# A change to a kernel

A Trainium2 kernel in Tile. Each change is traced through the code before it is run; then its result is given, and at the end why.

## The inputs

From the reference program:

~~~python
D_MODEL = 2048
BATCH = 1
SEQ = 256
DEPTH = 2
HEAD_DIM = 128
MIX_WIDTH = D_MODEL
N_HEADS_A = MIX_WIDTH // (2 * HEAD_DIM)
N_HEADS_B = MIX_WIDTH // (2 * HEAD_DIM)
N_HEADS_C = MIX_WIDTH // HEAD_DIM
N_KV_C = N_HEADS_C // 4
GRID_W = 64
NA_ROW_WIN = 8
NA_COL_WIN = 16
DILATED_BRANCHES = ((128, 1), (512, 4), (2048, 16))
C_RADIUS = 128
BAND_BLOCK = 128
D_FF = 4 * D_MODEL
NORM_EPS = 1e-6
NEG_INF = -1e30
kernel_name = "hybrid_natten_dilated_swa_encoder"
_drawn_inputs = setup_inputs
def setup_inputs(seed: int = 0) -> dict:
    key = jax.random.key(seed)
    ks = jax.random.split(key, 13)
    n_even = (DEPTH + 1) // 2
    n_odd = DEPTH // 2
    d = D_MODEL
    w_even_in = 3 * (N_HEADS_A + N_HEADS_B) * HEAD_DIM
    w_odd_in = (N_HEADS_C + 2 * N_KV_C) * HEAD_DIM
    f32 = jnp.float32
    return {
        'x': jax.random.normal(ks[0], (BATCH, SEQ, d), f32),
        'attn_norm': 1.0 + 0.02 * jax.random.normal(ks[1], (DEPTH, d), f32),
        'mlp_norm': 1.0 + 0.02 * jax.random.normal(ks[2], (DEPTH, d), f32),
        'w_mlp_in': jax.random.normal(ks[3], (DEPTH, d, D_FF), f32) * d ** -0.5,
        'w_mlp_out': jax.random.normal(ks[4], (DEPTH, D_FF, d), f32) * D_FF ** -0.5,
        'even_w_in': jax.random.normal(ks[5], (n_even, d, w_even_in), f32) * d ** -0.5,
        'even_rpb': 0.5 * jax.random.normal(ks[6], (n_even, N_HEADS_A, 2 * NA_ROW_WIN - 1, 2 * NA_COL_WIN - 1), f32),
        'even_w_out': jax.random.normal(ks[7], (n_even, MIX_WIDTH, d), f32) * MIX_WIDTH ** -0.5,
        'odd_w_qkv': jax.random.normal(ks[8], (n_odd, d, w_odd_in), f32) * d ** -0.5,
        'odd_sink': jax.random.normal(ks[9], (n_odd, N_HEADS_C), f32),
        'odd_w_out': jax.random.normal(ks[10], (n_odd, MIX_WIDTH, d), f32) * MIX_WIDTH ** -0.5,
        'final_norm': 1.0 + 0.02 * jax.random.normal(ks[11], (d,), f32),
    }
def setup_inputs(seed=0):
    import zlib
    import numpy as np
    out = dict(_drawn_inputs(seed))
    spreads = {}
    factors = {'attn_norm': 5.169, 'odd_sink': 2.797, 'final_norm': 2.896}
    for name, (base, spread) in spreads.items():
        noise = np.random.default_rng([zlib.crc32(name.encode()), seed]).standard_normal(out[name].shape)
        drawn = base * np.exp(spread * noise) if base else spread * noise
        out[name] = __import__('jax').numpy.asarray(drawn.astype(out[name].dtype))
    for name, factor in factors.items():
        out[name] = (out[name] * factor).astype(out[name].dtype)
    return out
~~~

## The kernel

This version passes the check below.

~~~python
from contextlib import ExitStack
import concourse.bass as bass
import concourse.tile as tile
from concourse import mybir
from concourse.masks import make_identity
from concourse._compat import with_exitstack
F32 = mybir.dt.float32
F32R = mybir.dt.float32r
AF = mybir.ActivationFunctionType
ALU = mybir.AluOpType
AX = mybir.AxisListType
PSUM = bass.MemoryType.PSUM
P = 128
T = 256
D = 2048
KT = D // P
FF = 8192
NH = 16
NKV = 4
GRID = 64
NEG = -1e30
EPS = 1e-6
SCALE = 128.0 ** -0.5
TW = 384
def slopes(n):
    return [2.0 ** (-8.0 * (i + 1) / n) for i in range(n)]
@with_exitstack
def encoder(ctx: ExitStack, tc: tile.TileContext, a: dict, outT: bass.AP):
    nc = tc.nc
    const = ctx.enter_context(tc.tile_pool(name="const", bufs=1))
    raw = ctx.enter_context(tc.tile_pool(name="raw", bufs=3))
    whi = ctx.enter_context(tc.tile_pool(name="whi", bufs=5))
    wlo = ctx.enter_context(tc.tile_pool(name="wlo", bufs=5))
    work = ctx.enter_context(tc.tile_pool(name="work", bufs=3))
    norm = ctx.enter_context(tc.tile_pool(name="norm", bufs=1))
    acc_ps = ctx.enter_context(tc.tile_pool(name="acc_ps", bufs=3, space=PSUM))
    aux_ps = ctx.enter_context(tc.tile_pool(name="aux_ps", bufs=1, space=PSUM))
    xs = const.tile([P, KT, T], F32, name="xs")
    g = const.tile([P, 5, KT], F32, name="g")
    nc.scalar.dma_start(g, a["gains"])
    for i in range(4):
        nc.scalar.dma_start(xs[:, 4 * i:4 * i + 4, :], a["xT"][:, 4 * i:4 * i + 4, :])
    u = const.tile([P, KT, 2, T], F32R, name="u")
    tabs = const.tile([P, 3, TW], F32, name="tabs")
    nc.gpsimd.dma_start(tabs, a["tabs"])
    mask_a = const.tile([P, GRID], F32, name="mask_a")
    nc.gpsimd.dma_start(mask_a, a["mask_a"])
    sink = const.tile([P, NH], F32, name="sink")
    nc.gpsimd.dma_start(sink, a["sink"].partition_broadcast(P))
    ident = const.tile([P, P], F32, name="ident")
    make_identity(nc, ident)
    ones = const.tile([P, P], F32, name="ones")
    nc.vector.memset(ones, 1.0)
    ssq = const.tile([P, T], F32, name="ssq")
    rb = const.tile([P, T], F32, name="rb")
    rb2 = const.tile([P, T], F32, name="rb2")
    def load_unit(src, pieces=2):
        r = raw.tile([P, KT, P], F32, name="r")
        parts = []
        n = KT // pieces
        for i in range(pieces):
            s = slice(i * n, (i + 1) * n)
            if pieces > 2 or i == 0:
                d = s if pieces > 2 else slice(0, KT)
                nc.sync.dma_start(r[:, d, :], src[:, d, :])
            h = whi.tile([P, KT // 2, P], F32R, name="h")
            l = wlo.tile([P, KT // 2, P], F32R, name="l")
            nc.scalar.activation(h[:, :n, :], r[:, s, :], AF.Copy)
            nc.vector.tensor_sub(l[:, :n, :], r[:, s, :], h[:, :n, :].bitcast(F32))
            parts.append((h, l))
        return parts, n
    def unit_matmuls(ps, src, act, first=True, last=True, pieces=2):
        parts, n = load_unit(src, pieces)
        for k in range(KT):
            h, l = parts[k // n]
            nc.tensor.matmul(ps, h[:, k % n, :], act[:, k].rearrange("p a t -> p (a t)"),
                             start=first and k == 0, stop=False)
            nc.tensor.matmul(ps[:, :T], l[:, k % n, :], act[:, k, 0, :],
                             start=False, stop=last and k == KT - 1)
    def joined(ps):
        t = work.tile([P, T], F32, name="t")
        nc.scalar.activation(t, ps[:, T:], AF.Copy)
        z = work.tile([P, T], F32, name="z")
        nc.vector.tensor_add(z, ps[:, :T], t)
        return z
    def split(hi, lo, src):
        nc.scalar.activation(hi, src, AF.Copy)
        nc.vector.tensor_sub(lo, src, hi.bitcast(F32))
    def prepare(k, which, first=False):
        x = xs[:, k, :]
        if which < 4:
            nc.scalar.activation(u[:, k, 0, :], x, AF.Copy, scale=g[:, which, k:k + 1])
            nc.vector.scalar_tensor_tensor(u[:, k, 1, :], x, g[:, which, k:k + 1],
                                           u[:, k, 0, :].bitcast(F32), op0=ALU.mult, op1=ALU.subtract)
        if k == 0:
            nc.scalar.activation(ssq, x, AF.Square)
        else:
            sq = work.tile([P, T], F32, name="sq")
            nc.scalar.activation(sq, x, AF.Square)
            nc.vector.tensor_add(ssq, ssq, sq)
    def finish_norm(squared):
        ps = aux_ps.tile([P, 512], F32, name="m_ps", bufs=2)
        nc.tensor.matmul(ps[:, :T], ones, ssq, start=True, stop=True)
        v = norm.tile([P, T], F32, name="v")
        nc.vector.tensor_scalar(v, ps[:, :T], 1.0 / D, EPS, op0=ALU.mult, op1=ALU.add)
        r0 = norm.tile([P, T], F32, name="r0")
        nc.scalar.activation(r0, v, AF.Ln)
        nc.scalar.activation(r0, r0, AF.Exp, scale=-0.5)
        e = norm.tile([P, T], F32, name="e")
        nc.vector.scalar_tensor_tensor(e, r0, -0.5, r0, op0=ALU.mult, op1=ALU.mult)
        nc.vector.tensor_mul(e, e, v)
        nc.vector.scalar_tensor_tensor(rb, e, 1.5, r0, op0=ALU.add, op1=ALU.mult)
        if squared:
            nc.vector.tensor_mul(rb2, rb, rb)
    def projected(src, scale, pool, name, bufs, pieces=1):
        ps = acc_ps.tile([P, 2 * T], F32, name="acc")
        unit_matmuls(ps, src, u, pieces=pieces)
        z = joined(ps)
        nc.vector.scalar_tensor_tensor(z, z, scale, rb, op0=ALU.mult, op1=ALU.mult)
        return z
    def to_parts(z, pool, name, bufs):
        w = pool.tile([P, 2, T], F32R, name=name, bufs=bufs)
        split(w[:, 0, :], w[:, 1, :], z)
        return w
    def to_rows(z, pool, name, bufs):
        ps = aux_ps.tile([P, 512], F32, name="m_ps", bufs=2)
        for j in range(2):
            nc.tensor.transpose(ps[:, j * P:(j + 1) * P], z[:, j * P:(j + 1) * P], ident)
        w = pool.tile([P, 2, T], F32R, name=name, bufs=bufs)
        split(w[:, 0, :], w[:, 1, :], ps[:, :T])
        return w
    def attend(pool, o, head, q, k, v, biases, sink_col=None):
        s_ps = aux_ps.tile([P, 2, T], F32, name="s_ps", bufs=2)
        for i in range(2):
            qs = slice(i * P, (i + 1) * P)
            for n, (x, y) in enumerate(((0, 0), (0, 1), (1, 0))):
                nc.tensor.matmul(s_ps[:, i, :], q[:, x, qs], k[:, y, :], start=n == 0, stop=n == 2)
        s = pool.tile([P, 2, T], F32, name="s", bufs=2)
        st = pool.tile([P, 8], F32, name="st", bufs=4)
        for i in range(2):
            nc.vector.tensor_tensor_reduce(s[:, i, :], s_ps[:, i, :], biases[i], -1.0, 3e38,
                                           ALU.add, ALU.min, st[:, i:i + 1])
        nm, den = st[:, 0:2], st[:, 2:4]
        if sink_col is not None:
            nc.vector.tensor_scalar(nm, nm, sink_neg[:, head:head + 1], None, op0=ALU.min)
            nc.vector.tensor_scalar(st[:, 4:6], nm, sink_col, None, op0=ALU.add)
            nc.scalar.activation(st[:, 6:8], st[:, 4:6], AF.Exp)
        e = s
        for i in range(2):
            nc.scalar.activation(e[:, i, :], s[:, i, :], AF.Exp, bias=st[:, i:i + 1], scale=-1.0,
                                 accum_out=st[:, 2 + i:3 + i])
        if sink_col is not None:
            nc.vector.tensor_add(den, den, st[:, 6:8])
        rd = pool.tile([P, 2], F32, name="rd", bufs=4)
        nc.vector.reciprocal(rd, den)
        pn = e
        for i in range(2):
            nc.vector.tensor_scalar(pn[:, i, :], e[:, i, :], rd[:, i:i + 1], None, op0=ALU.mult)
        p_ps = aux_ps.tile([P, 2, T], F32, name="p_ps", bufs=1)
        for j in range(2):
            for i in range(2):
                nc.tensor.transpose(p_ps[:, j, i * P:(i + 1) * P], pn[:, i, j * P:(j + 1) * P], ident)
        pt = pool.tile([P, 2, 2, T], F32R, name="pt", bufs=2)
        split(pt[:, 0], pt[:, 1], p_ps)
        o_ps = aux_ps.tile([P, 512], F32, name="m_ps", bufs=2)
        n = 0
        for j in range(2):
            js = slice(j * P, (j + 1) * P)
            for x, y in ((0, 0), (0, 1), (1, 0)):
                nc.tensor.matmul(o_ps[:, :T], v[:, x, js], pt[:, y, j, :], start=n == 0, stop=n == 5)
                n += 1
        split(o[:, head, 0, :], o[:, head, 1, :], o_ps[:, :T])
    def add_to_residual(ps, c, scale=None):
        z = joined(ps)
        if scale is not None:
            nc.vector.tensor_mul(z, z, scale)
        nc.vector.tensor_add(xs[:, c, :], xs[:, c, :], z)
    def project_out(w, o, which):
        for c in range(KT):
            ps = acc_ps.tile([P, 2 * T], F32, name="acc")
            unit_matmuls(ps, w[c], o)
            add_to_residual(ps, c)
            prepare(c, which)
    def toeplitz(pool, slope, which):
        t = pool.tile([P, TW], F32, name="toep", bufs=2)
        nc.vector.scalar_tensor_tensor(t, tabs[:, 0, :], -slope, tabs[:, which, :], op0=ALU.mult, op1=ALU.add)
        return [t[:, P - P * i:P - P * i + T] for i in range(2)]
    def mlp(layer, which_next):
        with tc.tile_pool(name=f"mlp{layer}", bufs=1) as pool:
            for b in range(2):
                hid = pool.tile([P, 2 * KT, 2, T], F32R, name="hid")
                for j in range(2 * KT):
                    ps = acc_ps.tile([P, 2 * T], F32, name="acc")
                    unit_matmuls(ps, a["w_mlp_in"][layer, b * 2 * KT + j], u)
                    z = joined(ps)
                    nc.vector.scalar_tensor_tensor(z, z, 0.0, z, op0=ALU.max, op1=ALU.mult)
                    split(hid[:, j, 0, :], hid[:, j, 1, :], z)
                    if b == 0 and j == 0:
                        finish_norm(True)
                for c in range(KT):
                    ps = acc_ps.tile([P, 2 * T], F32, name="acc")
                    for half in range(2):
                        unit_matmuls(ps, a["w_mlp_out"][layer, b, c, half], hid[:, half * KT:(half + 1) * KT],
                                     first=half == 0, last=half == 1)
                    add_to_residual(ps, c, rb2)
                    if b == 1:
                        prepare(c, which_next)
    for k in range(KT):
        prepare(k, 0)
    with tc.tile_pool(name="attn0", bufs=1) as pool:
        o = pool.tile([P, NH, 2, T], F32R, name="o")
        rel = pool.tile([P, 8, 6, GRID], F32, name="rel")
        for h in range(8):
            rev = pool.tile([P, 6, GRID], F32, name="rev", bufs=2)
            for r in range(2):
                src = bass.AP(tensor=a["rpb"].tensor, offset=a["rpb"].offset + h * 465 + (5 - r) * 31 - 48,
                              ap=[[1, GRID], [31, 6], [1, GRID]])
                nc.gpsimd.dma_start(rev[r * GRID:(r + 1) * GRID], src)
            nc.gpsimd.tensor_tensor(rel[:, h], rev[:, :, ::-1],
                                    mask_a[:, None, :].to_broadcast([P, 6, GRID]), op=ALU.add)
        w = a["even_w_in"]
        sl = slopes(8)
        for h in range(NH):
            base = h if h < 8 else 24 + h - 8
            z = []
            for i, sc in enumerate((SCALE, 1.0, 1.0)):
                ps = acc_ps.tile([P, 2 * T], F32, name="acc")
                unit_matmuls(ps, w[base + 8 * i], u, pieces=4 if h == 0 and i < 2 else 2)
                if h == 0 and i == 0:
                    finish_norm(False)
                zz = joined(ps)
                nc.vector.scalar_tensor_tensor(zz, zz, sc, rb, op0=ALU.mult, op1=ALU.mult)
                if i == 0:
                    q = to_parts(zz, pool, "q", 2)
                elif i == 1:
                    k = to_parts(zz, pool, "k", 2)
                else:
                    v = to_rows(zz, pool, "v", 2)
            if h < 8:
                biases = [rel[:, h, 2 - 2 * i:6 - 2 * i, :].rearrange("p j c -> p (j c)") for i in range(2)]
            else:
                biases = toeplitz(pool, sl[h - 8], 1)
            attend(pool, o, h, q, k, v, biases)
        project_out(a["even_w_out"], o, 1)
    mlp(0, 2)
    with tc.tile_pool(name="attn1", bufs=1) as pool:
        o = pool.tile([P, NH, 2, T], F32R, name="o")
        sink_neg = pool.tile([P, NH], F32, name="sink_neg")
        nc.vector.tensor_scalar(sink_neg, sink, -1.0, None, op0=ALU.mult)
        w = a["odd_w_qkv"]
        sl = slopes(16)
        def head_rows(col, sc):
            ps = acc_ps.tile([P, 2 * T], F32, name="acc")
            unit_matmuls(ps, w[col], u)
            if col == NH:
                finish_norm(False)
            zz = joined(ps)
            nc.vector.scalar_tensor_tensor(zz, zz, sc, rb, op0=ALU.mult, op1=ALU.mult)
            return zz
        for kv in range(NKV):
            k = to_parts(head_rows(NH + kv, 1.0), pool, "k", 2)
            v = to_rows(head_rows(NH + NKV + kv, 1.0), pool, "v", 2)
            for h in range(4 * kv, 4 * kv + 4):
                q = to_parts(head_rows(h, SCALE), pool, "q", 2)
                attend(pool, o, h, q, k, v, toeplitz(pool, sl[h], 2), sink[:, h:h + 1])
        project_out(a["odd_w_out"], o, 3)
    mlp(1, 4)
    finish_norm(False)
    with tc.tile_pool(name="fin", bufs=1) as pool:
        y = pool.tile([P, KT, T], F32, name="y")
        for k in range(KT):
            nc.vector.scalar_tensor_tensor(y[:, k, :], xs[:, k, :], g[:, 4, k:k + 1], rb,
                                           op0=ALU.mult, op1=ALU.mult)
            if k % 4 == 3:
                nc.sync.dma_start(outT[:, k - 3:k + 1, :], y[:, k - 3:k + 1, :])
def _tables(np):
    d = np.abs(np.arange(P)[:, None] - np.arange(TW)[None, :] + P)
    count = (d <= 64).astype(np.int64) + (d % 4 == 0) + (d % 16 == 0)
    tabs = np.zeros((P, 3, TW), np.float32)
    tabs[:, 0] = d
    tabs[:, 1] = np.where(count > 0, np.log(np.maximum(count, 1)), NEG)
    tabs[:, 2] = np.where(d <= 128, 0.0, NEG)
    c = np.arange(P) % GRID
    start = np.clip(c - 8, 0, GRID - 16)
    col = np.arange(GRID)[None, :]
    inside = (col >= start[:, None]) & (col < start[:, None] + 16)
    return tabs, np.where(inside, 0.0, NEG).astype(np.float32)
def _units(np, w):
    k, n = w.shape
    return np.ascontiguousarray(w.reshape(k // P, P, n // P, P).transpose(2, 1, 0, 3))
def kernel(**inputs):
    import numpy as np
    import concourse.bacc as bacc
    from concourse.bass_utils import run_bass_kernel_spmd
    x = {k: np.asarray(v) for k, v in inputs.items()}
    tabs, mask_a = _tables(np)
    gains = np.concatenate([np.stack([x["attn_norm"][i], x["mlp_norm"][i]]) for i in range(2)]
                           + [x["final_norm"][None]])
    host = {
        "xT": x["x"][0].T.reshape(KT, P, T).transpose(1, 0, 2),
        "gains": gains.reshape(5, KT, P).transpose(2, 0, 1),
        "tabs": tabs,
        "mask_a": mask_a,
        "rpb": x["even_rpb"][0][:, :, ::-1],
        "sink": x["odd_sink"][0],
        "even_w_in": _units(np, x["even_w_in"][0]),
        "even_w_out": _units(np, x["even_w_out"][0]),
        "odd_w_qkv": _units(np, x["odd_w_qkv"][0]),
        "odd_w_out": _units(np, x["odd_w_out"][0]),
        "w_mlp_in": np.stack([_units(np, x["w_mlp_in"][i]) for i in range(2)]),
        "w_mlp_out": np.ascontiguousarray(
            x["w_mlp_out"].reshape(2, 2, 2, KT, P, KT, P).transpose(0, 1, 5, 2, 4, 3, 6)),
    }
    nc = bacc.Bacc("TRN2", target_bir_lowering=False, num_devices=1)
    arrays, args = {}, {}
    for name, v in host.items():
        v = np.ascontiguousarray(v)
        arrays[f"in_{name}"] = v
        args[name] = nc.dram_tensor(f"in_{name}", v.shape, mybir.dt.from_np(v.dtype), kind="ExternalInput").ap()
    outT = nc.dram_tensor("outT", (P, KT, T), F32, kind="ExternalOutput").ap()
    with tile.TileContext(nc) as tc:
        encoder(tc, args, outT)
    r = run_bass_kernel_spmd(nc, [arrays], core_ids=[0])
    got = r.results[0]["outT"]
    return np.ascontiguousarray(got.transpose(1, 0, 2).reshape(1, D, T).transpose(0, 2, 1))
~~~

## The check

Each version is built for the chip and then run in the instruction-level simulator with its race detector on. The run must end, and the outputs must be finite and agree with the reference within bounds. A version can fail by a data race, a semaphore race, a deadlock, NaN or inf, wrong values, a read of memory that it has not written, or a refusal by the build. The simulator fills memory that was never written with NaN and refuses most reads of bytes that still belong to an earlier tile. Tile gives a tile its slot at its first write; tiles of one tag take their slots in the order in which the code first writes them, while other ready work may be reordered; a deadlock over slots is found when the kernel is built.

## Change 1, to the kernel above

~~~diff
--- before.py
+++ after.py
@@ -2,7 +2,6 @@
 import concourse.bass as bass
 import concourse.tile as tile
 from concourse import mybir
-from concourse.masks import make_identity
 from concourse._compat import with_exitstack
 F32 = mybir.dt.float32
 F32R = mybir.dt.float32r
@@ -32,247 +31,416 @@
     whi = ctx.enter_context(tc.tile_pool(name="whi", bufs=5))
     wlo = ctx.enter_context(tc.tile_pool(name="wlo", bufs=5))
     work = ctx.enter_context(tc.tile_pool(name="work", bufs=3))
-    norm = ctx.enter_context(tc.tile_pool(name="norm", bufs=1))
     acc_ps = ctx.enter_context(tc.tile_pool(name="acc_ps", bufs=3, space=PSUM))
     aux_ps = ctx.enter_context(tc.tile_pool(name="aux_ps", bufs=1, space=PSUM))
     xs = const.tile([P, KT, T], F32, name="xs")
+    u = const.tile([P, KT, 2, T], F32R, name="u")
     g = const.tile([P, 5, KT], F32, name="g")
-    nc.scalar.dma_start(g, a["gains"])
-    for i in range(4):
-        nc.scalar.dma_start(xs[:, 4 * i:4 * i + 4, :], a["xT"][:, 4 * i:4 * i + 4, :])
-    u = const.tile([P, KT, 2, T], F32R, name="u")
     tabs = const.tile([P, 3, TW], F32, name="tabs")
-    nc.gpsimd.dma_start(tabs, a["tabs"])
     mask_a = const.tile([P, GRID], F32, name="mask_a")
-    nc.gpsimd.dma_start(mask_a, a["mask_a"])
     sink = const.tile([P, NH], F32, name="sink")
-    nc.gpsimd.dma_start(sink, a["sink"].partition_broadcast(P))
+    sink_neg = const.tile([P, NH], F32, name="sink_neg")
     ident = const.tile([P, P], F32, name="ident")
-    make_identity(nc, ident)
     ones = const.tile([P, P], F32, name="ones")
-    nc.vector.memset(ones, 1.0)
+    eps = const.tile([P, 1], F32, name="eps")
     ssq = const.tile([P, T], F32, name="ssq")
     rb = const.tile([P, T], F32, name="rb")
     rb2 = const.tile([P, T], F32, name="rb2")
-    def load_unit(src, pieces=2):
-        r = raw.tile([P, KT, P], F32, name="r")
+    rcol = const.tile([P, 2], F32, name="rcol")
+    warmed = const.tile([P, 1], F32, name="warmed")
+    nc.scalar.dma_start(g, a["gains"])
+    nc.vector.memset(eps, EPS)
+    nc.vector.memset(ones, 1.0)
+    def warm(func):
+        nc.scalar.activation(warmed, eps, func)
+    warm(AF.Sqrt)
+    AHEAD = 1
+    HALF = KT // 2
+    pending_src = []
+    loaded = []
+    def load_piece(r, src, lo, n):
+        h = whi.tile([P, HALF, P], F32R, name="h")
+        l = wlo.tile([P, HALF, P], F32R, name="l")
+        nc.scalar.activation(h[:, :n, :], r[:, lo:lo + n, :], AF.Copy)
+        nc.vector.tensor_sub(l[:, :n, :], r[:, lo:lo + n, :], h[:, :n, :].bitcast(F32))
+        return h, l
+    def take_unit():
+        while pending_src and len(loaded) <= AHEAD:
+            src = pending_src.pop(0)
+            r = raw.tile([P, KT, P], F32, name="r")
+            nc.sync.dma_start(r, src)
+            loaded.append([load_piece(r, src, i * HALF, HALF) for i in range(2)])
+        return loaded.pop(0)
+    now = [0]
+    tasks = []
+    def later(steps, fn):
+        tasks.append((now[0] + steps, len(tasks), fn))
+        tasks.sort(key=lambda t: t[0])
+    def run_due():
+        while tasks and tasks[0][0] <= now[0]:
+            tasks.pop(0)[2]()
+    def tick():
+        now[0] += 1
+        run_due()
+    def finish_tasks():
+        while tasks:
+            now[0] = max(now[0], tasks[0][0])
+            run_due()
+    def k_range(ps, parts, act, ks, first=True, last=True, summed=False):
+        for k in ks:
+            h, l = parts[k // HALF]
+            start, stop = first and k == 0, last and k == KT - 1
+            if summed:
+                nc.tensor.matmul(ps[:, :T], h[:, k % HALF, :], act[:, k, 0, :], start=start, stop=False)
+                nc.tensor.matmul(ps[:, :T], h[:, k % HALF, :], act[:, k, 1, :], start=False, stop=False)
+            else:
+                nc.tensor.matmul(ps, h[:, k % HALF, :], act[:, k].rearrange("p a t -> p (a t)"),
+                                 start=start, stop=False)
+            nc.tensor.matmul(ps[:, :T], l[:, k % HALF, :], act[:, k, 0, :], start=False, stop=stop)
+            if k % 4 == 3:
+                tick()
+    def unit(done, act, srcs=1, summed=False):
+        ps = acc_ps.tile([P, 2 * T], F32, name="acc")
+        for i in range(srcs):
+            k_range(ps, take_unit(), act[:, i * KT:(i + 1) * KT], range(KT), i == 0, i == srcs - 1, summed)
+        done(ps)
+    def some_units(done, act):
+        ps = [acc_ps.tile([P, 2 * T], F32, name="acc") for _ in done]
         parts = []
-        n = KT // pieces
-        for i in range(pieces):
-            s = slice(i * n, (i + 1) * n)
-            if pieces > 2 or i == 0:
-                d = s if pieces > 2 else slice(0, KT)
-                nc.sync.dma_start(r[:, d, :], src[:, d, :])
-            h = whi.tile([P, KT // 2, P], F32R, name="h")
-            l = wlo.tile([P, KT // 2, P], F32R, name="l")
-            nc.scalar.activation(h[:, :n, :], r[:, s, :], AF.Copy)
-            nc.vector.tensor_sub(l[:, :n, :], r[:, s, :], h[:, :n, :].bitcast(F32))
-            parts.append((h, l))
-        return parts, n
-    def unit_matmuls(ps, src, act, first=True, last=True, pieces=2):
-        parts, n = load_unit(src, pieces)
-        for k in range(KT):
-            h, l = parts[k // n]
-            nc.tensor.matmul(ps, h[:, k % n, :], act[:, k].rearrange("p a t -> p (a t)"),
-                             start=first and k == 0, stop=False)
-            nc.tensor.matmul(ps[:, :T], l[:, k % n, :], act[:, k, 0, :],
-                             start=False, stop=last and k == KT - 1)
+        for i in range(len(done)):
+            parts.append(take_unit())
+            k_range(ps[i], parts[i], act, range(KT - 2))
+        for i in range(len(done)):
+            k_range(ps[i], parts[i], act, range(KT - 2, KT))
+            done[i](ps[i])
     def joined(ps):
-        t = work.tile([P, T], F32, name="t")
+        t = work.tile([P, T], F32, name="t", bufs=2)
         nc.scalar.activation(t, ps[:, T:], AF.Copy)
-        z = work.tile([P, T], F32, name="z")
+        z = work.tile([P, T], F32, name="z", bufs=5)
         nc.vector.tensor_add(z, ps[:, :T], t)
         return z
     def split(hi, lo, src):
         nc.scalar.activation(hi, src, AF.Copy)
         nc.vector.tensor_sub(lo, src, hi.bitcast(F32))
-    def prepare(k, which, first=False):
-        x = xs[:, k, :]
-        if which < 4:
-            nc.scalar.activation(u[:, k, 0, :], x, AF.Copy, scale=g[:, which, k:k + 1])
-            nc.vector.scalar_tensor_tensor(u[:, k, 1, :], x, g[:, which, k:k + 1],
-                                           u[:, k, 0, :].bitcast(F32), op0=ALU.mult, op1=ALU.subtract)
+    def gained(k, which):
+        x, gk = xs[:, k, :], g[:, which, k:k + 1]
+        if which == 4:
+            nc.scalar.activation(x, x, AF.Copy, scale=gk)
+        else:
+            nc.scalar.activation(u[:, k, 0, :], x, AF.Copy, scale=gk)
+            nc.vector.scalar_tensor_tensor(u[:, k, 1, :], x, gk, u[:, k, 0, :].bitcast(F32),
+                                           op0=ALU.mult, op1=ALU.subtract)
+    def squares(k):
         if k == 0:
-            nc.scalar.activation(ssq, x, AF.Square)
+            nc.scalar.activation(ssq, xs[:, k, :], AF.Square)
         else:
-            sq = work.tile([P, T], F32, name="sq")
-            nc.scalar.activation(sq, x, AF.Square)
+            sq = work.tile([P, T], F32, name="sq", bufs=2)
+            nc.scalar.activation(sq, xs[:, k, :], AF.Square)
             nc.vector.tensor_add(ssq, ssq, sq)
-    def finish_norm(squared):
+    norm = {"ready": False, "waiting": []}
+    def finish_norm(last=None):
         ps = aux_ps.tile([P, 512], F32, name="m_ps", bufs=2)
-        nc.tensor.matmul(ps[:, :T], ones, ssq, start=True, stop=True)
-        v = norm.tile([P, T], F32, name="v")
+        nc.tensor.matmul(ps[:, :T], ones, ssq, start=True, stop=last is None)
+        if last is not None:
+            nc.tensor.matmul(ps[:, :T], ones, last, start=False, stop=True)
+        r0 = work.tile([P, T], F32, name="sq", bufs=2)
+        nc.scalar.activation(r0, ps[:, :T], AF.Sqrt, bias=eps, scale=1.0 / D)
+        v = work.tile([P, T], F32, name="v", bufs=1)
         nc.vector.tensor_scalar(v, ps[:, :T], 1.0 / D, EPS, op0=ALU.mult, op1=ALU.add)
-        r0 = norm.tile([P, T], F32, name="r0")
-        nc.scalar.activation(r0, v, AF.Ln)
-        nc.scalar.activation(r0, r0, AF.Exp, scale=-0.5)
-        e = norm.tile([P, T], F32, name="e")
+        nc.vector.reciprocal(r0, r0)
+        e = work.tile([P, T], F32, name="e", bufs=1)
         nc.vector.scalar_tensor_tensor(e, r0, -0.5, r0, op0=ALU.mult, op1=ALU.mult)
         nc.vector.tensor_mul(e, e, v)
         nc.vector.scalar_tensor_tensor(rb, e, 1.5, r0, op0=ALU.add, op1=ALU.mult)
-        if squared:
-            nc.vector.tensor_mul(rb2, rb, rb)
-    def projected(src, scale, pool, name, bufs, pieces=1):
-        ps = acc_ps.tile([P, 2 * T], F32, name="acc")
-        unit_matmuls(ps, src, u, pieces=pieces)
-        z = joined(ps)
-        nc.vector.scalar_tensor_tensor(z, z, scale, rb, op0=ALU.mult, op1=ALU.mult)
-        return z
-    def to_parts(z, pool, name, bufs):
-        w = pool.tile([P, 2, T], F32R, name=name, bufs=bufs)
-        split(w[:, 0, :], w[:, 1, :], z)
-        return w
-    def to_rows(z, pool, name, bufs):
-        ps = aux_ps.tile([P, 512], F32, name="m_ps", bufs=2)
+    def norm_for_heads():
+        finish_norm()
+        warm(AF.Exp)
+        norm["ready"] = True
+        while norm["waiting"]:
+            norm["waiting"].pop(0)()
+        def columns():
+            ps = aux_ps.tile([P, 512], F32, name="m_ps", bufs=2)
+            for j in range(2):
+                nc.tensor.transpose(ps[:, j * P:(j + 1) * P], rb[:, j * P:(j + 1) * P], ident)
+            nc.vector.tensor_copy(rcol, ps[:, 0:2 * P:P])
+        later(3, columns)
+    def norm_for_mlp():
+        finish_norm()
+        nc.vector.tensor_mul(rb2, rb, rb)
+        norm["ready"] = False
+    def head_parts(pool, name, bufs, scale, keep):
+        def done(ps):
+            z = joined(ps)
+            def rest():
+                nc.vector.scalar_tensor_tensor(z, z, scale, rb, op0=ALU.mult, op1=ALU.mult)
+                w = pool.tile([P, 2, T], F32R, name=name, bufs=bufs)
+                split(w[:, 0, :], w[:, 1, :], z)
+                keep.append(w)
+            if norm["ready"]:
+                rest()
+            else:
+                norm["waiting"].append(rest)
+        return done
+    def value_pair(pool, keep):
+        ps = acc_ps.tile([P, 2, T], F32, name="acc")
+        for half in range(2):
+            parts = take_unit()
+            for kk in range(HALF):
+                k = half * HALF + kk
+                h, l = (w.rearrange("p k c -> p (k c)")[:, (kk % 4) * T:(kk % 4 + 1) * T] for w in parts[kk // 4])
+                for j in range(2):
+                    js = slice(j * P, (j + 1) * P)
+                    for n, (x, y) in enumerate(((0, h), (0, l), (1, h))):
+                        nc.tensor.matmul(ps[:, j, :], u[:, k, x, js], y,
+                                         start=k == 0 and j == 0 and n == 0,
+                                         stop=k == KT - 1 and n == 2, skip_group_check=True)
+                if kk % 2 == 1:
+                    tick()
+        assert norm["ready"]
+        w = pool.tile([P, 2, 2, T], F32R, name="v", bufs=1)
         for j in range(2):
-            nc.tensor.transpose(ps[:, j * P:(j + 1) * P], z[:, j * P:(j + 1) * P], ident)
-        w = pool.tile([P, 2, T], F32R, name=name, bufs=bufs)
-        split(w[:, 0, :], w[:, 1, :], ps[:, :T])
-        return w
-    def attend(pool, o, head, q, k, v, biases, sink_col=None):
-        s_ps = aux_ps.tile([P, 2, T], F32, name="s_ps", bufs=2)
-        for i in range(2):
-            qs = slice(i * P, (i + 1) * P)
-            for n, (x, y) in enumerate(((0, 0), (0, 1), (1, 0))):
-                nc.tensor.matmul(s_ps[:, i, :], q[:, x, qs], k[:, y, :], start=n == 0, stop=n == 2)
-        s = pool.tile([P, 2, T], F32, name="s", bufs=2)
-        st = pool.tile([P, 8], F32, name="st", bufs=4)
-        for i in range(2):
-            nc.vector.tensor_tensor_reduce(s[:, i, :], s_ps[:, i, :], biases[i], -1.0, 3e38,
-                                           ALU.add, ALU.min, st[:, i:i + 1])
-        nm, den = st[:, 0:2], st[:, 2:4]
-        if sink_col is not None:
-            nc.vector.tensor_scalar(nm, nm, sink_neg[:, head:head + 1], None, op0=ALU.min)
-            nc.vector.tensor_scalar(st[:, 4:6], nm, sink_col, None, op0=ALU.add)
-            nc.scalar.activation(st[:, 6:8], st[:, 4:6], AF.Exp)
-        e = s
-        for i in range(2):
-            nc.scalar.activation(e[:, i, :], s[:, i, :], AF.Exp, bias=st[:, i:i + 1], scale=-1.0,
-                                 accum_out=st[:, 2 + i:3 + i])
-        if sink_col is not None:
-            nc.vector.tensor_add(den, den, st[:, 6:8])
-        rd = pool.tile([P, 2], F32, name="rd", bufs=4)
-        nc.vector.reciprocal(rd, den)
-        pn = e
-        for i in range(2):
-            nc.vector.tensor_scalar(pn[:, i, :], e[:, i, :], rd[:, i:i + 1], None, op0=ALU.mult)
-        p_ps = aux_ps.tile([P, 2, T], F32, name="p_ps", bufs=1)
-        for j in range(2):
+            nc.scalar.activation(w[:, 0, j, :], ps[:, j, :], AF.Copy, scale=rcol[:, j:j + 1])
+            nc.vector.scalar_tensor_tensor(w[:, 1, j, :], ps[:, j, :], rcol[:, j:j + 1],
+                                           w[:, 0, j, :].bitcast(F32), op0=ALU.mult, op1=ALU.subtract)
+        keep.append(w)
+    def attend(pool, o, head, q, k, v, side, biases, sunk=False):
+        def scores():
+            if not q or not k:
+                later(1, scores)
+                return
+            qh, kh, bias = q[0], k[0], biases()
+            s_ps = aux_ps.tile([P, 2, T], F32, name="s_ps", bufs=2)
             for i in range(2):
-                nc.tensor.transpose(p_ps[:, j, i * P:(i + 1) * P], pn[:, i, j * P:(j + 1) * P], ident)
-        pt = pool.tile([P, 2, 2, T], F32R, name="pt", bufs=2)
-        split(pt[:, 0], pt[:, 1], p_ps)
-        o_ps = aux_ps.tile([P, 512], F32, name="m_ps", bufs=2)
-        n = 0
-        for j in range(2):
-            js = slice(j * P, (j + 1) * P)
-            for x, y in ((0, 0), (0, 1), (1, 0)):
-                nc.tensor.matmul(o_ps[:, :T], v[:, x, js], pt[:, y, j, :], start=n == 0, stop=n == 5)
-                n += 1
-        split(o[:, head, 0, :], o[:, head, 1, :], o_ps[:, :T])
-    def add_to_residual(ps, c, scale=None):
-        z = joined(ps)
-        if scale is not None:
-            nc.vector.tensor_mul(z, z, scale)
-        nc.vector.tensor_add(xs[:, c, :], xs[:, c, :], z)
-    def project_out(w, o, which):
-        for c in range(KT):
-            ps = acc_ps.tile([P, 2 * T], F32, name="acc")
-            unit_matmuls(ps, w[c], o)
-            add_to_residual(ps, c)
-            prepare(c, which)
+                qs = slice(i * P, (i + 1) * P)
+                for n, (x, y) in enumerate(((0, 0), (0, 1), (1, 0))):
+                    nc.tensor.matmul(s_ps[:, i, :], qh[:, x, qs], kh[:, y, :], start=n == 0, stop=n == 2)
+            s = pool.tile([P, 2, T], F32, name="s", bufs=2)
+            st = pool.tile([P, 8], F32, name="st", bufs=4)
+            rd = pool.tile([P, 2], F32, name="rd", bufs=4)
+            for i in range(2):
+                nc.vector.tensor_tensor_reduce(s[:, i, :], s_ps[:, i, :], bias[i], -1.0, 3e38,
+                                               ALU.add, ALU.min, st[:, i:i + 1])
+            nm, den = st[:, 0:2], st[:, 2:4]
+            if sunk:
+                nc.vector.tensor_scalar(nm, nm, sink_neg[:, head:head + 1], None, op0=ALU.min)
+            for i in range(2):
+                nc.scalar.activation(s[:, i, :], s[:, i, :], AF.Exp, bias=st[:, i:i + 1], scale=-1.0,
+                                     accum_out=st[:, 2 + i:3 + i])
+            if sunk:
+                nc.scalar.activation(st[:, 6:8], nm, AF.Exp, bias=sink[:, head:head + 1])
+                nc.vector.tensor_add(den, den, st[:, 6:8])
+            nc.vector.reciprocal(rd, den)
+            for i in range(2):
+                nc.vector.tensor_scalar(s[:, i, :], s[:, i, :], rd[:, i:i + 1], None, op0=ALU.mult)
+            later(LAG_P, lambda: weights(s))
+        def weights(s):
+            p_ps = aux_ps.tile([P, 2, T], F32, name="p_ps", bufs=1)
+            for j in range(2):
+                for i in range(2):
+                    nc.tensor.transpose(p_ps[:, j, i * P:(i + 1) * P], s[:, i, j * P:(j + 1) * P], ident)
+            pt = pool.tile([P, 2, 2, T], F32R, name="pt", bufs=2)
+            split(pt[:, 0], pt[:, 1], p_ps)
+            state["pt"] = pt
+            state["at"] = now[0]
+            try_values()
+        def try_values():
+            if not v:
+                later(1, try_values)
+            else:
+                later(LAG_O, values)
+        def values():
+            pt, vv = state["pt"], v[0]
+            o_ps = aux_ps.tile([P, 512], F32, name="m_ps", bufs=2)
+            n = 0
+            for j in range(2):
+                for x, y in ((0, 0), (0, 1), (1, 0)):
+                    nc.tensor.matmul(o_ps[:, :T], vv[:, x, j, side * P:(side + 1) * P], pt[:, y, j, :],
+                                     start=n == 0, stop=n == 5)
+                    n += 1
+            split(o[:, head, 0, :], o[:, head, 1, :], o_ps[:, :T])
+        state = {}
+        later(LAG_S, scores)
+    LAG_S, LAG_P, LAG_O = 3, 4, 3
+    def project_out(o, which):
+        def done(c):
+            def fn(ps):
+                z = joined(ps)
+                nc.vector.tensor_add(xs[:, c, :], xs[:, c, :], z)
+                gained(c, which)
+                squares(c)
+            return fn
+        some_units([done(c) for c in range(3)], o)
+        warm(AF.Sqrt)
+        for c in range(3, KT):
+            unit(done(c), o)
     def toeplitz(pool, slope, which):
-        t = pool.tile([P, TW], F32, name="toep", bufs=2)
-        nc.vector.scalar_tensor_tensor(t, tabs[:, 0, :], -slope, tabs[:, which, :], op0=ALU.mult, op1=ALU.add)
-        return [t[:, P - P * i:P - P * i + T] for i in range(2)]
+        def fn():
+            t = pool.tile([P, TW], F32, name="toep", bufs=2)
+            nc.vector.scalar_tensor_tensor(t, tabs[:, 0, :], -slope, tabs[:, which, :],
+                                           op0=ALU.mult, op1=ALU.add)
+            return [t[:, P - P * i:P - P * i + T] for i in range(2)]
+        return fn
     def mlp(layer, which_next):
         with tc.tile_pool(name=f"mlp{layer}", bufs=1) as pool:
             for b in range(2):
                 hid = pool.tile([P, 2 * KT, 2, T], F32R, name="hid")
-                for j in range(2 * KT):
-                    ps = acc_ps.tile([P, 2 * T], F32, name="acc")
-                    unit_matmuls(ps, a["w_mlp_in"][layer, b * 2 * KT + j], u)
-                    z = joined(ps)
-                    nc.vector.scalar_tensor_tensor(z, z, 0.0, z, op0=ALU.max, op1=ALU.mult)
-                    split(hid[:, j, 0, :], hid[:, j, 1, :], z)
-                    if b == 0 and j == 0:
-                        finish_norm(True)
+                def hidden(j):
+                    def fn(ps):
+                        z = joined(ps)
+                        nc.vector.scalar_tensor_tensor(z, z, 0.0, z, op0=ALU.max, op1=ALU.mult)
+                        split(hid[:, j, 0, :], hid[:, j, 1, :], z)
+                    return fn
+                def added(c, final):
+                    def fn(ps):
+                        z = ps[:, :T] if final else joined(ps)
+                        y = work.tile([P, T], F32, name="y", bufs=2)
+                        nc.vector.tensor_mul(y, z, rb2)
+                        nc.vector.tensor_add(xs[:, c, :], xs[:, c, :], y)
+                        if b == 1:
+                            if final:
+                                gained_last()
+                            elif which_next == 4:
+                                squares(c)
+                                gained(c, which_next)
+                            else:
+                                gained(c, which_next)
+                                squares(c)
+                    return fn
+                if b == 0:
+                    some_units([hidden(0), hidden(1)], u)
+                    later(2, norm_for_mlp)
+                for j in range(2 if b == 0 else 0, 2 * KT):
+                    unit(hidden(j), u)
                 for c in range(KT):
-                    ps = acc_ps.tile([P, 2 * T], F32, name="acc")
-                    for half in range(2):
-                        unit_matmuls(ps, a["w_mlp_out"][layer, b, c, half], hid[:, half * KT:(half + 1) * KT],
-                                     first=half == 0, last=half == 1)
-                    add_to_residual(ps, c, rb2)
-                    if b == 1:
-                        prepare(c, which_next)
-    for k in range(KT):
-        prepare(k, 0)
+                    final = which_next == 4 and b == 1 and c == KT - 1
+                    unit(added(c, final), hid, srcs=2, summed=final)
+    w0, w1 = a["even_w_in"], a["odd_w_qkv"]
+    for p in range(8):
+        base = 2 * p if p < 4 else 24 + 2 * (p - 4)
+        for i in range(2):
+            pending_src.extend([w0[base + i], w0[base + 8 + i]])
+        pending_src.extend([a["even_w_v"][p, i] for i in range(2)])
+    pending_src.extend([a["even_w_out"][c] for c in range(KT)])
+    def mlp_units(layer):
+        for b in range(2):
+            pending_src.extend([a["w_mlp_in"][layer, b * 2 * KT + j] for j in range(2 * KT)])
+            pending_src.extend([a["w_mlp_out"][layer, b, c, i] for c in range(KT) for i in range(2)])
+    mlp_units(0)
+    for p in range(2):
+        pending_src.extend([w1[NH + 2 * p + i] for i in range(2)])
+        pending_src.extend([a["odd_w_v"][p, i] for i in range(2)])
+        pending_src.extend([w1[8 * p + i] for i in range(8)])
+    pending_src.extend([a["odd_w_out"][c] for c in range(KT)])
+    mlp_units(1)
+    STARTERS = 3
+    GROUPS = ((0, 2), (2, 4), (4, 8), (8, 12), (12, 16))
+    starters = [pending_src.pop(0) for _ in range(STARTERS)]
+    sps = [acc_ps.tile([P, 2 * T], F32, name="acc") for _ in range(STARTERS)]
+    rs = [raw.tile([P, KT, P], F32, name="r") for _ in range(STARTERS)]
+    for k0, k1 in GROUPS:
+        nc.sync.dma_start(xs[:, k0:k1, :], a["xT"][:, k0:k1, :])
+        for r, src in zip(rs, starters):
+            nc.sync.dma_start(r[:, k0:k1, :], src[:, k0:k1, :])
+    nc.sync.dma_start(ident, a["ident"])
+    nc.sync.dma_start(mask_a, a["mask_a"])
+    hl = [None] * STARTERS
+    for k0, k1 in GROUPS:
+        ks = slice(k0 % HALF, (k1 - 1) % HALF + 1)
+        if k0 % HALF == 0:
+            hl = [(whi.tile([P, HALF, P], F32R, name="h"), wlo.tile([P, HALF, P], F32R, name="l"))
+                  for _ in range(STARTERS)]
+        for i in range(STARTERS):
+            split(hl[i][0][:, ks, :], hl[i][1][:, ks, :], rs[i][:, k0:k1, :])
+            if i == 0:
+                for k in range(k0, k1):
+                    gained(k, 0)
+        for i in range(STARTERS):
+            h, l = hl[i]
+            for k in range(k0, k1):
+                nc.tensor.matmul(sps[i], h[:, k % HALF, :], u[:, k].rearrange("p a t -> p (a t)"),
+                                 start=k == 0, stop=False)
+                nc.tensor.matmul(sps[i][:, :T], l[:, k % HALF, :], u[:, k, 0, :], start=False, stop=k == KT - 1)
+    def some_squares(gi):
+        def fn():
+            for k in range(4 * gi, 4 * gi + 4):
+                squares(k)
+        return fn
+    for gi in range(4):
+        later(1 + gi, some_squares(gi))
+    later(8, norm_for_heads)
     with tc.tile_pool(name="attn0", bufs=1) as pool:
         o = pool.tile([P, NH, 2, T], F32R, name="o")
-        rel = pool.tile([P, 8, 6, GRID], F32, name="rel")
-        for h in range(8):
+        sl = slopes(8)
+        def grid_bias(h):
+            def fn():
+                rel = rels[h]
+                return [rel[:, 2 - 2 * i:6 - 2 * i, :].rearrange("p j c -> p (j c)") for i in range(2)]
+            return fn
+        rels = []
+        def make_grid_bias(h):
             rev = pool.tile([P, 6, GRID], F32, name="rev", bufs=2)
             for r in range(2):
                 src = bass.AP(tensor=a["rpb"].tensor, offset=a["rpb"].offset + h * 465 + (5 - r) * 31 - 48,
                               ap=[[1, GRID], [31, 6], [1, GRID]])
-                nc.gpsimd.dma_start(rev[r * GRID:(r + 1) * GRID], src)
-            nc.gpsimd.tensor_tensor(rel[:, h], rev[:, :, ::-1],
-                                    mask_a[:, None, :].to_broadcast([P, 6, GRID]), op=ALU.add)
-        w = a["even_w_in"]
-        sl = slopes(8)
-        for h in range(NH):
-            base = h if h < 8 else 24 + h - 8
-            z = []
-            for i, sc in enumerate((SCALE, 1.0, 1.0)):
-                ps = acc_ps.tile([P, 2 * T], F32, name="acc")
-                unit_matmuls(ps, w[base + 8 * i], u, pieces=4 if h == 0 and i < 2 else 2)
-                if h == 0 and i == 0:
-                    finish_norm(False)
-                zz = joined(ps)
-                nc.vector.scalar_tensor_tensor(zz, zz, sc, rb, op0=ALU.mult, op1=ALU.mult)
-                if i == 0:
-                    q = to_parts(zz, pool, "q", 2)
-                elif i == 1:
-                    k = to_parts(zz, pool, "k", 2)
-                else:
-                    v = to_rows(zz, pool, "v", 2)
-            if h < 8:
-                biases = [rel[:, h, 2 - 2 * i:6 - 2 * i, :].rearrange("p j c -> p (j c)") for i in range(2)]
-            else:
-                biases = toeplitz(pool, sl[h - 8], 1)
-            attend(pool, o, h, q, k, v, biases)
-        project_out(a["even_w_out"], o, 1)
+                nc.sync.dma_start(rev[r * GRID:(r + 1) * GRID], src)
+            rel = pool.tile([P, 6, GRID], F32, name="rel", bufs=4)
+            nc.gpsimd.tensor_tensor(rel, rev[:, :, ::-1], mask_a[:, None, :].to_broadcast([P, 6, GRID]),
+                                    op=ALU.add)
+            rels.append(rel)
+        for h in range(2):
+            make_grid_bias(h)
+        nc.sync.dma_start(tabs, a["tabs"])
+        nc.sync.dma_start(sink, a["sink"].partition_broadcast(P))
+        nc.gpsimd.tensor_scalar(sink_neg, sink, -1.0, None, op0=ALU.mult)
+        for p in range(8):
+            q, k, v = [[], []], [[], []], []
+            for i in range(2):
+                for j, (dst, name, sc) in enumerate(((q, "q", SCALE), (k, "k", 1.0))):
+                    done = head_parts(pool, name, 2, sc, dst[i])
+                    if p == 0 and 2 * i + j < STARTERS:
+                        done(sps[2 * i + j])
+                    else:
+                        unit(done, u)
+                h = 2 * p + i
+                attend(pool, o, h, q[i], k[i], v, i,
+                       grid_bias(h) if h < 8 else toeplitz(pool, sl[h - 8], 1))
+            if p < 3:
+                for h in range(2 * p + 2, 2 * p + 4):
+                    make_grid_bias(h)
+            value_pair(pool, v)
+        project_out(o, 1)
+        finish_tasks()
     mlp(0, 2)
     with tc.tile_pool(name="attn1", bufs=1) as pool:
         o = pool.tile([P, NH, 2, T], F32R, name="o")
-        sink_neg = pool.tile([P, NH], F32, name="sink_neg")
-        nc.vector.tensor_scalar(sink_neg, sink, -1.0, None, op0=ALU.mult)
-        w = a["odd_w_qkv"]
         sl = slopes(16)
-        def head_rows(col, sc):
-            ps = acc_ps.tile([P, 2 * T], F32, name="acc")
-            unit_matmuls(ps, w[col], u)
-            if col == NH:
-                finish_norm(False)
-            zz = joined(ps)
-            nc.vector.scalar_tensor_tensor(zz, zz, sc, rb, op0=ALU.mult, op1=ALU.mult)
-            return zz
-        for kv in range(NKV):
-            k = to_parts(head_rows(NH + kv, 1.0), pool, "k", 2)
-            v = to_rows(head_rows(NH + NKV + kv, 1.0), pool, "v", 2)
-            for h in range(4 * kv, 4 * kv + 4):
-                q = to_parts(head_rows(h, SCALE), pool, "q", 2)
-                attend(pool, o, h, q, k, v, toeplitz(pool, sl[h], 2), sink[:, h:h + 1])
-        project_out(a["odd_w_out"], o, 3)
+        for p in range(2):
+            k, v = [[], []], []
+            done = [head_parts(pool, "k", 2, 1.0, k[i]) for i in range(2)]
+            if p == 0:
+                some_units(done, u)
+                later(2, norm_for_heads)
+            else:
+                for i in range(2):
+                    unit(done[i], u)
+            value_pair(pool, v)
+            for i in range(8):
+                h = 8 * p + i
+                q = []
+                unit(head_parts(pool, "q", 2, SCALE, q), u)
+                attend(pool, o, h, q, k[i // 4], v, i // 4, toeplitz(pool, sl[h], 2), True)
+        project_out(o, 3)
+        finish_tasks()
+    last_sq = work.tile([P, T], F32, name="last_sq", bufs=1)
+    def gained_last():
+        nc.scalar.activation(last_sq, xs[:, KT - 1, :], AF.Square)
+        gained(KT - 1, 4)
     mlp(1, 4)
-    finish_norm(False)
-    with tc.tile_pool(name="fin", bufs=1) as pool:
-        y = pool.tile([P, KT, T], F32, name="y")
-        for k in range(KT):
-            nc.vector.scalar_tensor_tensor(y[:, k, :], xs[:, k, :], g[:, 4, k:k + 1], rb,
-                                           op0=ALU.mult, op1=ALU.mult)
-            if k % 4 == 3:
-                nc.sync.dma_start(outT[:, k - 3:k + 1, :], y[:, k - 3:k + 1, :])
+    finish_norm(last_sq)
+    for k0, k1 in ((0, 1), (1, 2)) + tuple((k, k + 2) for k in range(2, KT, 2)):
+        ks = slice(k0, k1)
+        nc.vector.tensor_mul(xs[:, ks, :], xs[:, ks, :], rb[:, None, :].to_broadcast([P, k1 - k0, T]))
+        nc.sync.dma_start(outT[:, ks, :], xs[:, ks, :])
 def _tables(np):
     d = np.abs(np.arange(P)[:, None] - np.arange(TW)[None, :] + P)
     count = (d <= 64).astype(np.int64) + (d % 4 == 0) + (d % 16 == 0)
@@ -288,6 +456,10 @@
 def _units(np, w):
     k, n = w.shape
     return np.ascontiguousarray(w.reshape(k // P, P, n // P, P).transpose(2, 1, 0, 3))
+def _value_units(np, w):
+    k, n = w.shape
+    return np.ascontiguousarray(
+        w.reshape(2, KT // 2, P, n // T, T).transpose(3, 0, 2, 1, 4).reshape(n // T, 2, P, KT, P))
 def kernel(**inputs):
     import numpy as np
     import concourse.bacc as bacc
@@ -301,9 +473,12 @@
         "gains": gains.reshape(5, KT, P).transpose(2, 0, 1),
         "tabs": tabs,
         "mask_a": mask_a,
+        "ident": np.eye(P, dtype=np.float32),
         "rpb": x["even_rpb"][0][:, :, ::-1],
         "sink": x["odd_sink"][0],
         "even_w_in": _units(np, x["even_w_in"][0]),
+        "even_w_v": np.concatenate([_value_units(np, x["even_w_in"][0][:, c:c + 1024]) for c in (2048, 5120)]),
+        "odd_w_v": _value_units(np, x["odd_w_qkv"][0][:, 2560:]),
         "even_w_out": _units(np, x["even_w_out"][0]),
         "odd_w_qkv": _units(np, x["odd_w_qkv"][0]),
         "odd_w_out": _units(np, x["odd_w_out"][0]),
~~~

### Trace

**Step 1. Hunks in order.**
- The `make_identity` import goes; `ident` now comes by DMA from a new host array.
- The `norm` pool goes. `sink_neg`, `eps`, `rcol`, `warmed` join `const`.
- Weight loading becomes a queue: `pending_src`, `loaded`, `take_unit`, tags `r`, `h`, `l`.
- A tick scheduler (`later`, `tick`, `finish_tasks`) decides the code order of attention work.
- `k_range`, `unit`, `some_units` use `acc`; `summed` writes only `ps[:, :T]`.
- `gained`/`squares` replace `prepare`; `finish_norm` uses Sqrt and `reciprocal`.
- `value_pair` computes V for two heads in one `acc` bank with one start flag.
- `attend` becomes three delayed tasks; `v` has one slot, `rel` four.
- Starters: three units are loaded in five groups.
- The tail scales `xs` in place and stores it.
- Host: `_value_units`, `even_w_v`, `odd_w_v`, `ident`.

**Step 2. Space.** PSUM: `acc` 3 + `m_ps` 2 + `s_ps` 2 + `p_ps` 1 = 8 banks. SBUF per partition in attn0, with small tiles at 32-byte multiples: const = 16384+32768+320+4608+256+64+64+512+512+3·1024+3·32 = 58656. raw 24576, whi and wlo 40960, work = (t2+z5+sq2+v1+e1+y2+last_sq1)·1024 = 14336. Pool: o 32768, rev 3072, rel 6144, q and k 8192, v 4096, s 4096, st and rd 256, pt 8192, toep 3072 = 69888. The sum is 208416. The Trainium skill's SBUF page gives about 208 KiB usable, 212992 bytes, so it fits, though closely.

**Step 3. Unit order against consumers.** The queue gives q0,k0,q1,k1,v,v for pair 0. `starters` pops q0,k0,q1, and `done(sps[2 * i + j])` takes indices 0,1,2 in the same order; the fourth goes through `unit`. For p=4 the base is 24, k is 32, matching the old `24 + h - 8`. Odd pair: k,k, v,v, eight q; the attn1 loop consumes the same. MLP out is `for c ... for i`, consumed by `srcs=2`. The orders agree.

**Step 4. Value layout.** `_value_units` yields (pair, half, P, 8, 256) seen as 16×128. Chunk kk begins at column 256·kk; `parts[kk // 4]` holds 1024 columns and the slice is `(kk % 4) * T`. For kk=5: part 1, columns 256..511, correct. Even V heads start at 16·128=2048 and 40·128=5120, odd at 20·128=2560. `side * P` picks the head. Output rows are tokens, so `rcol[:, j:j+1]` is the proper scale. The numbers hold.

**Step 5. Does one start flag suffice in `value_pair`?** Only k=0, j=0, n=0 starts. By the PSUM page, that clears bits for the whole bank over the written quadrants; M is 128, so all four. The first j=1 matmul then finds clear bits and overwrites, and later ones add. Order on the PE is program order for these matmuls into one bank of one tile, and no other matmul writes that bank meanwhile, because ticked tasks use `m_ps`, `s_ps`, `p_ps`. This is the page's first idiom, with disjoint columns.

**Step 6. The norm in pair 0.** After the starters `now` is 0. Squares run at ticks 1..4, norm at 8. q0,k0,q1 put three `z` tiles into `waiting`; the k1 unit ticks to 4 and adds a fourth; z has five slots. Head 0's scores come due at 3 and retry each tick. `value_pair` runs ticks 5..12: at 8 `norm_for_heads` stands ahead of both retries in the stable sort, so q and k exist when they run. `columns` writes `rcol` at 11, before its read after tick 12. The assert holds. `ssq` is complete at 4. In attn1 `ready` is False from `norm_for_mlp`; norm comes at the second tick of `value_pair`, columns at the fifth.

**Step 7. Is `o` complete before `project_out` reads it?** Let N be the tick at head 15's `attend`. Scores N+3, weights N+7. V is appended after N+8, so `try_values` succeeds at N+9 and `values` runs at N+12. `some_units` reads heads 0..13 first, ticking N+9..N+17 over three units. Head 13 finished 12 ticks after its own attend, at N−12. Heads 14 and 15 are read only in the tails after N+17. In attn1 head 15 has v at once: values at N+10. Its first `project_out` unit starts at tick N, though, with head 14 attended at N−4 and finished N+6, head 13 at N−8 and finished N+2. Unit 0 reads `o[:, 13]` at k=13, after its tick at k=11, which is N+3. Head 13 is written at N+2, at k=7. Head 12 is done at N−2. Head 15 at N+10 falls after the third unit's ticks, N+7..N+9, so is it too late?

**Step 8. Recount for attn1's last head.** Ticks: unit 0 gives N+1..N+3, unit 1 N+4..N+6, unit 2 N+7..N+9. The tail of unit 0 reads k=14, then k=15, and ticks only after the k=15 matmuls. Values for head 15 need +3, then `LAG_P` +4, then `LAG_O` +3. `weights` at N+7 calls `try_values`, which sees v and schedules `values` at N+10. The tail of unit 0 comes while `now` is N+9, so its k=15 matmuls read `o[:, 15]` ahead of any write in code order. The tick to N+10, which writes it, comes inside `if k % 4 == 3: tick()`, after those matmuls.

**Step 9. Could anything write `o[:, 15]` earlier?** The lags are `LAG_S, LAG_P, LAG_O = 3, 4, 3`, ten ticks in total. `q` and `k` are nonempty at N+3 since `norm["ready"]` is True, so no shift arises. `some_units` offers only 3·3=9 ticks before the first tail: `range(KT - 2)` is k=0..13, ticking at 3, 7, 11. `finish_tasks()` stands after `project_out`. The only writer is `split(o[:, head, 0, :], ...)` in `values`. Tile derives order from traced accesses, so the later write becomes a write after the read. `o` in attn1 is a fresh tile in a new pool; slices 0..14 are written, slice 15 is not. Those bytes were last covered, if anything, by `hid` of `mlp0` or earlier pools. The units for c=1 and c=2 read after tick N+10 and are sound.

**Step 10. Remaining places.** `whi` has five slots; three held units need u0b, u1b, u2 and the next, and u0a and u1a free after k=7, so no cycle. Scores for `rel` 0,1 run at tick 8 before slots are reused. `v`'s single slot: pair 0 of attn1 ends at +10, next write at +16. `summed` keeps all three products. `gained_last` is bound before `mlp(1, 4)`. The tail scales once by gain and once by `rb`.

**Step 11. Weighing.** Attn0 is saved by the eight ticks of `value_pair` before `project_out`; attn1 has no such gap and falls one tick short. The read of `o[:, 15]` precedes its write on every schedule, since code order fixes the dependency. The forecast is a refused read of unwritten or foreign bytes in the first output unit of the second layer; NaN or wrong values would be the sequel only if that read were let through.

Verdict before the run: it reads memory that it has not written, or goes out of bounds (chance of passing: 4 in 100).

### Result

The version read memory that it had not written, or went out of bounds.

~~~text
RuntimeError: Attempt to read data for sbuf tensor o_10542 (id: 1488) accessed memory that's potentially conflicting with
  - hid_7387 (line 286, id: 1040)
~~~

## Trying a fix

Steps 8 and 9 found this: `o_10542` is the second layer's `o`, whose slice 15 `values` would write only at N+10, after unit 0's tail reads it at N+9. The unwritten bytes still belong to `hid_7387` of `mlp(0, 2)`. One tick less of lag suffices.

~~~diff
--- before.py
+++ after.py
@@ -261,5 +261,5 @@
         state = {}
         later(LAG_S, scores)
-    LAG_S, LAG_P, LAG_O = 3, 4, 3
+    LAG_S, LAG_P, LAG_O = 3, 4, 2
     def project_out(o, which):
         def done(c):
~~~

Head 15 now runs `values` at N+9, inside the third unit's tick at k=11, before any tail reads `o[:, 15]`. In the first layer its values move from N+12 to N+11, inside unit 0's ticks N+9 to N+11. Slots of `v`, `pt` and `m_ps` are held no longer in code order, and no space is added. The new schedule and the second MLP with its tail, not reached in the failing run, are the remaining risks. Chance of passing: 91 in 100.

The patched version passed the check.

The run confirms the lag as the fault and that nothing it hid fails the check; the patched version was not run on a chip. The patch cures the fault, since the write now precedes the read in code order. It gives up one tick between `weights` and `values` for every head and leaves no spare tick at N+9. Lowering `LAG_P` by one, or calling `finish_tasks()` before the tails in `some_units`, would also put the write before the read in code order.

## Why change 1 failed

The deciding rule is Tile's, not the code's: Tile takes dependencies from traced order, so outside a run-time loop a write of a tile traced after the read is made to wait for it and cannot feed it. In the first kernel `attend` ran straight through before `project_out`, so no count of ticks was needed.

On a chip (not run) the same matmuls would multiply stale `hid` data into output block c=0, giving wrong values.

The trace in hindsight. Steps 7 to 9 decided it, by the count of ticks and the place of the last tick after the k=15 matmuls. Recounted, and holding: the space sum of 208416 bytes, the `rcol` write at tick 11 against its read after 12, `values` in the first layer at N+12 against tails after N+17, and the value offsets 2048, 5120 and 2560. The result settles step 9's doubt about whose bytes lay there. Step 10's slot claims fit a build that reached the simulator, and the patched version's pass covers the second MLP and the tail, which the failing run had not reached.

To carry over. When work is deferred by counted ticks in a build-time queue, count the ticks between the last deferral and the first read of its output for every caller, and check on which side of the read the last tick falls.
